# A change to a kernel

A Trainium2 kernel in raw Bass. Each change is traced through the code before it is run; then its result is given, and at the end why.

## The inputs

From the reference program:

~~~python
D_MODEL = 1024
BATCH = 1
SEQ = 1024
DEPTH = 1
DEC_BATCH = 8
DEC_SEQ = 1
PAST_LEN = 8192
PAGE_SIZE = 128
MIX_W = D_MODEL // 2
CHUNK = 128
A_GROUPS = 4
CONV_B = 3
POOL_WINDOWS = (2, 4, 8, 16)
POOL_CTX = 15
CONV_D = 31
N_BRANCH = 4
N_GROUPS_MOE = 4
EXPERTS_PER_GROUP = 8
N_EXPERTS = N_GROUPS_MOE * EXPERTS_PER_GROUP
TOP_K = 2
D_EXPERT = D_MODEL // 4
MOE_BLOCK = 128
EPS = 1e-6
D_IN = 2 * MIX_W + 3 * MIX_W + MIX_W + 2 * MIX_W + N_BRANCH * D_MODEL
SPLITS = (MIX_W, 2 * MIX_W, 3 * MIX_W, 4 * MIX_W, 5 * MIX_W, 6 * MIX_W, 7 * MIX_W, 8 * MIX_W)
kernel_name = 'hybrid_gmlp_conv_pool_conformer_hmoe_step'
~~~

The reference program's inputs, by name, type and shape:

~~~text
x_prompt: float32 [1, 1024, 1024]
x_sample: float32 [8, 1, 1024]
state_conv_b: float32 [1, 8, 2, 512]
state_pool: float32 [1, 8, 15, 512]
state_conv_d: float32 [1, 8, 30, 512]
c_prompt: float32 [1, 1024]
c_sample: float32 [8, 1024]
w_mod: float32 [1, 1024, 6144]
b_mod: float32 [1, 6144]
norm1_g: float32 [1, 1024]
norm2_g: float32 [1, 1024]
w_in: float32 [1, 1024, 8192]
a_ln_g: float32 [1, 512]
a_ln_b: float32 [1, 512]
a_ws: float32 [1, 4, 128, 128]
a_bs: float32 [1, 4, 128]
conv_b_w: float32 [1, 3, 512]
pool_w: float32 [1, 4, 128, 128]
pool_scale: float32 [1, 512]
conv_d_w: float32 [1, 31, 512]
conv_d_b: float32 [1, 512]
d_ln_g: float32 [1, 512]
d_ln_b: float32 [1, 512]
w_branch: float32 [1, 4, 512, 1024]
w_out: float32 [1, 1024, 1024]
w_rg: float32 [1, 1024, 4]
b_rg: float32 [1, 4]
w_re: float32 [1, 1024, 32]
b_re: float32 [1, 32]
w_eg: float32 [1, 32, 1024, 256]
w_eu: float32 [1, 32, 1024, 256]
w_ed: float32 [1, 32, 256, 1024]
final_g: float32 [1024]
~~~

## The kernel

This version passes the check below. Parts that the changes do not touch are left out, as marked.

~~~python
from contextlib import ExitStack
import numpy as np
import concourse.bass as bass
from concourse import mybir
F32 = mybir.dt.float32
F32R = mybir.dt.float32r
I32 = mybir.dt.int32
U32 = mybir.dt.uint32
ALU = mybir.AluOpType
ACT = mybir.ActivationFunctionType
AXX = mybir.AxisListType.X
P = 128
D = 1024
KD = D // P
LP = 1024
NS = 8
T = LP + NS
# ... lines 18 to 20 left out
KW = W // P
NV = 1 + NS
CD = 31
PC = 15
EPS = 1e-6
SLAB = 2 * D
TILES = LP // P + 1
NE = 32
NG = 4
FE = 256
BLOCKS = 50
MIN_BLOCKS = 18
NPAIR = 24
GUW = KD * 2 * FE
YB = 6
EW = GUW + 2 * D
GLW = CD - 1 + T
SW = T + 32
MIX_PAIRS = {"D": 4, "A": 2, "B": 6, "C": 2}
N_GROUPS = 2 * (sum(MIX_PAIRS.values()) + 4 * KD)
# ... lines 41 to 44 left out
def columns():
    at, where = 0, {}
# ... lines 47 to 51 left out
        where[name] = (at, at + n)
        at += n
    return where, at
COLS, SMALL = columns()
LOADED = COLS["modT"][0]
def early_columns():
    at, where = 0, {}
    for name, n in (("wv", KD * W), ("st_d", KW * NS * (CD - 1)), ("st_p", KW * NS * PC), ("alg", W),
                    ("alb", W), ("aws", KW * P), ("abs", KW * P), ("vs", W)):
        where[name] = (at, at + n)
# ... lines 62 to 67 left out
R3W = 535 + KD * 36
class Steps:
    def __init__(self, eng, sem):
        self.eng, self.sem, self.n = eng, sem, 0
    def link(self, ins):
        ins.then_inc(self.sem, 1)
        self.n = self.n + 1
        self.eng.wait_ge(self.sem, self.n)
# ... lines 76 to 78 left out
    def done(self, turns):
        self.n = self.base + turns * self.per
def evacuated(q):
    n = (6 if q % 2 == 0 else 4) + q // 2
    if q >= Q0["C"]:
        n += 1 + min(2, (q - Q0["C"]) // 2)
    return n
def build(nc, A, O):
    ctx = ExitStack()
# ... lines 88 to 145 stand in the diff
            return sm[:, a:b]
# ... lines 147 to 152 stand in the diff
        modT = c("modT").rearrange("p (n v) -> p n v", n=16)
        mod_rows = [S[:, at:at + 512] for at in (SW, SW + 512, 2 * SW + 512)]
        xT = G[:, 0:KD * T].rearrange("p (k t) -> p k t", k=KD)
        gl = G[:, 0:KW * GLW].rearrange("p (c t) -> p c t", c=KW)
        dc = G[:, KW * GLW:].rearrange("p (c t) -> p c t", c=KW)
        vn = G[:, KW * GLW:KW * GLW + 8 * W].rearrange("p (n c) -> p n c", n=8)
        mm = m[:, :].rearrange("p (k t) -> p k t", k=KD)
        yh = y_hi[:, :].rearrange("p (c t) -> p c t", c=KW)
        yl = y_lo[:, :].rearrange("p (c t) -> p c t", c=KW)
        yh3 = y_hi[:, :].rearrange("p (c a t) -> p c a t", c=KW, a=NT)
# ... lines 163 to 184 left out
        def sbf(n, off=0, width=T):
            return S[:, n * SW + off:n * SW + off + width]
# ... lines 187 to 194 left out
        zeros_ready, y_zero = sem("zeros_ready"), sem("y_zero")
# ... lines 196 to 222 left out
        hi_done = sem("hi_done")
        lo_done = sem("lo_done")
        grp = sem("grp")
        evac = [sem("evac0"), sem("evac1")]
# ... lines 227 to 239 left out
        ln_lo = sem("ln_lo")
        dve_step = sem("dve_step")
        stored = sem("stored")
        tails_b = sem("tails_b")
# ... lines 244 to 251 stand in the diff
        o_prod = sem("o_prod")
        o_read = sem("o_read")
        x1_done = sem("x1_done")
        x1_out = [sem("x1_out0"), sem("x1_out1")]
# ... lines 256 to 283 left out
        y1_in = [sem("y1_in%d" % j) for j in range(YB)]
        y2_in = [sem("y2_in%d" % j) for j in range(YB)]
        x1_in = [sem("x1_in%d" % j) for j in range(YB)]
# ... lines 287 to 290 left out
        out_st = [sem("out_st%d" % j) for j in range(YB)]
# ... lines 292 to 297 left out
        def tile_rows(t):
            return (t * P, P) if t < TILES - 1 else (LP, NS)
        def r(name):
            a, b = R3[name] if name in R3 else None
            return r3[:, a:b]
        def send(sp, t):
            at, n = tile_rows(t)
            sp.wait_ge(c_done, t + 1)
            sp.dma_start(O["y"][at:at + n, :], x1[0:n, t % YB, :]).then_inc(out_st[t % YB], 16)
        def load_x1(sp, t):
            at, n = tile_rows(t)
            sp.dma_start(x1[0:n, t % YB, :], x1d[at:at + n, :]).then_inc(x1_in[t % YB], 16)
        def load_rows(sp, dst, dst_s, vec, done):
# ... lines 311 to 318 stand in the diff
        @block.sync
        def _(sp):
            sp.dma_start(sm[:, 0:LOADED], A["small"]).then_inc(small_in, 16)
            def load_slab(j):
                sp.dma_start(slab[j], A["w_mod"][j]).then_inc(slab_in[j if j < 8 else j % 4], 16)
            sp.dma_start(xT, A["xT"]).then_inc(x_in, 16)
            for j in range(8):
                load_slab(j)
                if j == 6:
                    sp.dma_start(mod_const[:, :, :], A["mod_const"].rearrange("p (s n) -> p s n", s=4)).then_inc(const_in, 16)
            rawf = raw[:, :, :].rearrange("p a n -> p (a n)")
            sp.dma_start(m[:, 0:KD * W], A["early"][:, 0:KD * W]).then_inc(wv_in, 16)
            sp.dma_start(m[:, KD * W:EARLY_LOADED], A["early"][:, KD * W:]).then_inc(early_in, 16)
            sp.dma_start(rawf, A["w_mix"][0]).then_inc(raw_in, 16)
# ... lines 333 to 341 left out
            sp.dma_start(O["keep_b"], A["state_b"][:, 1:2, :]).then_inc(stored, 16)
            sp.dma_start(O["keep_p"], A["state_p"][:, 1:PC, :]).then_inc(stored, 16)
            sp.dma_start(O["keep_d"], A["state_d"][:, 1:CD - 1, :]).then_inc(stored, 16)
            pair, gpair = 0, 0
            for name in ("D", "A", "gA", "B", "gB", "C", "gC", "gD"):
                n = MIX_PAIRS.get(name, KD)
                src, at = (A["w_mix"], pair) if name in MIX_PAIRS else (A["w_gate"], gpair)
                q0 = Q0[name]
                width = src.shape[2]
                with sp.Fori(1 if name == "D" else 0, n) as i:
                    sp.wait_ge(hi_done, q0 + 2 * i)
                    sp.wait_ge(lo_done, q0 + 2 * i)
                    sp.dma_start(rawf[:, 0:width], src[bass.ds(at + i, 1)].rearrange("o p n -> (o p) n")
                                 ).then_inc(raw_in, 16)
                    if name not in MIX_PAIRS:
                        for a in range(2):
                            sp.dma_start(yd[bass.ds((i + (MIN_BLOCKS + gpair)) * P, P), a * 512:(a + 1) * 512],
                                         zeros[:, :]).then_inc(y_zero, 16)
# ... lines 360 to 363 left out
                if name == "D":
# ... lines 365 to 368 left out
                    sp.dma_start(O["v_s"], e("vs")[0:NS, :]).then_inc(stored, 16)
                if name == "gA":
                    sp.wait_ge(evac[0], evacuated(8))
                    sp.dma_start(O["tail_d"], gl[:, :, LP:LP + CD - 1 + NS]).then_inc(stored, 16)
            sp.wait_ge(tails_b, 1)
# ... lines 374 to 405 stand in the diff
                at, n = tile_rows(t)
                sp.wait_ge(x1_done, t + 1)
                sp.dma_start(x1d[at:at + n, :], xt[0:n, t % 2, :]).then_inc(x1_out[t % 2], 16)
                sp.wait_ge(h2_done, t + 1)
                sp.dma_start(h2d[at:at + n, :], h2[0:n, t % 2, :]).then_inc(h2_out[t % 2], 16)
                if t + 2 < TILES:
                    sp.wait_ge(x1_out[t % 2], 16 * (t // 2 + 1))
                    n2 = tile_rows(t + 2)[1]
                    sp.dma_start(xt[0:n2, t % 2, :], A["x_tok"][(t + 2) * P:(t + 2) * P + n2, :]
                                 ).then_inc(xt_in[t % 2], 16)
# ... lines 416 to 421 left out
            rest = sp.value_load(block_e[0:1, BLOCKS:BLOCKS + 1], min_val=0, max_val=NPAIR - 1)
            def load_experts(i, s, wait):
                ex = sp.value_load(block_e[0:1, bass.ds(2 * i + s, 1)], min_val=0, max_val=NE - 1)
                if wait:
                    sp.wait_ge(gu_prod, 2 * i + s - 1)
                sp.dma_start(we[:, s, 0:GUW], A["w_exp"][bass.ds(ex, 1), :, 0:GUW].rearrange("o p n -> (o p) n")
                             ).then_inc(we_in[s], 16)
                if wait:
                    sp.wait_ge(y_prod, 2 * i + s - 1)
                sp.dma_start(we[:, s, GUW:], A["w_exp"][bass.ds(ex, 1), :, GUW:].rearrange("o p n -> (o p) n")
# ... lines 432 to 442 stand in the diff
            for t in range(TILES):
                send(sp, t)
                if t >= 1 and t + YB - 1 < TILES:
                    sp.wait_ge(out_st[t - 1], 16)
                    load_x1(sp, t + YB - 1)
            for j in range(YB):
                sp.wait_ge(out_st[j], 16 * (2 if j + YB < TILES else 1))
            sp.wait_ge(stored, 16 * 7)
        @block.tensor
        def _(pe):
# ... lines 453 to 471 left out
            for t in range(TILES):
                at, n = tile_rows(t)
# ... lines 474 to 488 left out
            def group(q, s, before, rh, rl, nk):
                pe.wait_ge(hi_done, q + 1)
                pe.wait_ge(lo_done, q + 1)
# ... lines 492 to 512 left out
            for g in range(KW):
# ... lines 514 to 519 left out
                pe.wait_ge(evac[s], evacuated(q))
# ... lines 521 to 533 left out
            def ln_sums(which):
                pe.wait_ge(evac[which], evacuated(Q0["C"] + which) - 1)
# ... lines 536 to 544 left out
            for ch in range(KW):
# ... lines 546 to 552 left out
                group(q, ch % 2, evacuated(q), h3h, h3l, KD)
            pool_mix(2)
            group(Q0["gC"], 0, evacuated(Q0["gC"]), h3h, h3l, KD)
            pool_mix(3)
            pe.wait_ge(y_done, 3 * KW)
# ... lines 558 to 568 stand in the diff
                if t < 2:
                    pe.wait_ge(evac[t], evacuated(N_GROUPS - 2 + t) + 1)
# ... lines 571 to 577 stand in the diff
                mmi.then_inc(o_prod, 1)
            def turn_h2(t):
                at, n = tile_rows(t)
                pe.wait_ge(h2_done, t + 1)
                if t:
                    pe.wait_ge(h2T_done, t)
                for k in range(KD):
                    mmi = pe.transpose(ps[:, 4 + k // 4, (k % 4) * P:(k % 4) * P + n],
                                       h2[0:n, t % 2, k * P:(k + 1) * P], ident[0:n, 0:n])
                mmi.then_inc(h2_turned, 1)
            def logits(t):
                at, n = tile_rows(t)
# ... lines 590 to 595 stand in the diff
                mmi.then_inc(logit_prod, 1)
            for t in range(TILES + 2):
                if t < TILES:
                    project(t)
# ... lines 600 to 613 left out
            def turn(i, s, first=False):
# ... lines 615 to 662 left out
        def _(act):
            act.wait_ge(x_in, 16)
            act.wait_ge(small_in, 16)
            for k in range(KD):
                if k >= 2:
                    act.wait_ge(sq_added, max(1, k - 2))
                act.activation(sbf(k % 2), xT[:, k, :], ACT.Square).then_inc(sq_ready, 1)
            act.wait_ge(rstd_in, 1)
            act.activation(sbf(0), sbf(0), ACT.Sqrt).then_inc(rstd_ready, 1)
            act.wait_ge(h_f32, 1)
            act.activation(h_hi[:, :, LP:T], h_f[:, :, LP:T], ACT.Copy).then_inc(h_hi_done, 1)
            for k in range(KD):
                act.activation(h_hi[:, k, 0:LP], xT[:, k, 0:LP], ACT.Identity, bias=modT[:, k, 0:1],
                               scale=modT[:, 8 + k, 0:1]).then_inc(h_hi_done, 1)
                if k in (2, 5):
                    half = slice((k // 3) * KD * W // 2, (k // 3 + 1) * KD * W // 2)
                    act.wait_ge(wv_in, 16)
                    act.activation(y_hi[:, half], e("wv")[:, half], ACT.Copy).then_inc(wv_hi, 1)
            def split_hi(pr, s, wait=True):
                act.wait_ge(raw_in, 16 * (pr + 1))
                if wait:
                    act.wait_ge(grp, 2 * pr + s - 1)
                act.activation(w_hi[:, s, :, :].rearrange("p k n -> p (k n)"), raw[:, s, :], ACT.Copy
                               ).then_inc(hi_done, 1)
# ... lines 687 to 702 left out
            with act.Fori(0, 4) as i:
                split_hi(i + 1, 0)
                act.wait_ge(grp, 2 * i + 2)
                act.wait_ge(evac[0], evacuated(0) + i)
                act.activation(three(sbf(0)), pset(1), ACT.Sigmoid).then_inc(evac[1], 1)
                split_hi(i + 1, 1)
            for g in range(KW):
                q, s = Q0["A"] + g, g % 2
                act.wait_ge(grp, q + 1)
                if g < 2:
                    act.wait_ge(evac[0], evacuated(6) + 1)
                else:
                    act.wait_ge(y_done, g - 1)
                act.activation(smp[:, s, :], ps[:, 3 * s, 400:400 + NS], ACT.Identity, bias=c("bs00")[:, g:g + 1],
# ... lines 717 to 722 stand in the diff
                    act.wait_ge(grp, q0 + 2 * i + 1)
                    act.wait_ge(evac[1], evacuated(q0 + 1) + i)
                    act.activation(three(sbf(0)), pset(0), ACT.Sigmoid).then_inc(evac[0], 1)
                    if more:
                        split_hi(q0 // 2 + i + 1, 0)
# ... lines 728 to 737 stand in the diff
                act.wait_ge(grp, q + 1)
                if j % 3 == 0:
                    act.wait_ge(evac[(q - 2) % 2] if j else evac[1], evacuated(q - 2) + 1 if j else evacuated(q - 1) + 1)
                    act.activation(three(sbf(0)), pset(s), ACT.Copy).then_inc(evac[s], 1)
# ... lines 742 to 746 left out
            for ch in range(KW):
# ... lines 748 to 751 left out
                act.wait_ge(grp, q + 1)
# ... lines 753 to 756 left out
                act.activation(three(sbf(0, PC)), pset(s), ACT.Copy).then_inc(evac[s], 1)
# ... lines 758 to 762 left out
            gates("gC")
            act.wait_ge(ln_y, KW)
            act.wait_ge(grp, Q0["gD"])
# ... lines 766 to 786 stand in the diff
            def h2_columns(t):
                n = tile_rows(t)[1]
                act.wait_ge(h2_turned, t + 1)
                if t:
                    act.wait_ge(logit_prod, t)
                act.activation(h2T[:, :, 0:n].rearrange("p (a k) n -> p a k n", a=2),
                               ps[:, 4:6, :].rearrange("p a (k n) -> p a k n", k=4)[:, :, :, 0:n], ACT.Copy
                               ).then_inc(h2T_done, 1)
            def exponentials(t):
                n = tile_rows(t)[1]
                act.wait_ge(gexp_in, t + 1)
                act.activation(rt[0:n, 60:64], rt[0:n, 0:4], ACT.Exp, bias=rt[0:n, 142:143],
                               accum_out=rt[0:n, 143:144]).then_inc(gexp_done, 1)
                act.wait_ge(eexp_in, t + 1)
                act.activation(rt[0:n, 145:146], rt[0:n, 144:145], ACT.Exp).then_inc(eexp_done, 1)
# ... lines 802 to 809 left out
            act.wait_ge(y_zero, 16 * 2 * (BLOCKS - MIN_BLOCKS))
# ... lines 811 to 817 left out
            def silu(b, s, used=True):
# ... lines 819 to 821 left out
                act.activation(sg[:, :], ps[:, 2 + s, 0:FE], ACT.Silu).then_inc(silu_done, 1)
            def store(b, s):
                act.wait_ge(y_copied, b + 1)
                act.dma_start(yd[bass.ds(b * P, P), :], yb[:, s, :]).then_inc(y_out[s], 16)
# ... lines 826 to 840 left out
            def scale_y1(t):
                n, j = tile_rows(t)[1], t % YB
                act.wait_ge(y1_in[j], 16 * (t // YB + 1))
# ... lines 844 to 846 left out
            for t in range(TILES + 1):
# ... lines 848 to 854 left out
                if t:
                    n, v = tile_rows(t - 1)[1], 2 * ((t - 1) % 2) + 1
                    act.wait_ge(c_var, t)
                    act.activation(cs[0:n, v:v + 1], cs[0:n, v:v + 1], ACT.Sqrt).then_inc(c_rstd, 1)
        @block.gpsimd
        def _(pool):
            pool.memset(zeros[:, :], 0.0).then_inc(zeros_ready, 1)
# ... lines 862 to 869 left out
            def split_lo(pr, s, wait=True):
                pool.wait_ge(raw_in, 16 * (pr + 1))
                pool.wait_ge(hi_done, 2 * pr + s + 1)
                if wait:
                    pool.wait_ge(grp, 2 * pr + s - 1)
                pool.tensor_tensor(w_lo[:, s, :, :].rearrange("p k n -> p (k n)"), raw[:, s, :],
                                   w_hi[:, s, :, :].rearrange("p k n -> p (k n)").bitcast(F32), ALU.subtract
                                   ).then_inc(lo_done, 1)
            pool.wait_ge(mod_ready, 3)
            split_lo(0, 0, False)
            split_lo(0, 1, False)
# ... lines 881 to 897 stand in the diff
            pool.wait_ge(h2_out[0], 16 * 5)
            pool.wait_ge(h2_out[1], 16 * 4)
            for ch in range(2):
                for t in range(TILES):
                    n = tile_rows(t)[1]
                    j = ch * TILES + t
                    pool.indirect_dma_start(
                        tabd, bass.IndirectOffsetOnAxis(ap=slots[0:n, j:j + 1].bitcast(U32), axis=0),
                        tokid[0:n, t:t + 1], None).then_inc(ids_done, 16)
            pool.wait_ge(ids_done, 16 * 2 * TILES)
            rest = pool.value_load(block_e[0:1, BLOCKS:BLOCKS + 1], min_val=0, max_val=NPAIR - 1)
            def gather(i, s, used=True):
# ... lines 910 to 912 left out
                pool.dma_start(idx[:, s:s + 1], tabd[bass.ds(b * P, P), :]).then_inc(idx_in[s], 16)
# ... lines 914 to 928 left out
            for t in range(TILES):
                n, s = tile_rows(t)[1], t % YB
                if t >= YB:
                    pool.wait_ge(c_done, t - YB + 1)
# ... lines 933 to 939 left out
        def _(dve):
            steps = Steps(dve, dve_step)
            link = steps.link
            SUB, ADD, MUL = ALU.subtract, ALU.add, ALU.mult
            tt, ts, stt, cp = dve.tensor_tensor, dve.tensor_scalar, dve.scalar_tensor_tensor, dve.tensor_copy
            for k in range(1, KD):
# ... lines 946 to 948 left out
                tt(sbf(2), sbf(0 if k == 1 else 2), sbf(k % 2), ADD).then_inc(sq_added, 1)
# ... lines 950 to 954 left out
            for k in range(KD):
                tt(xT[:, k, :], xT[:, k, :], sbf(0), MUL).then_inc(scaled, 1)
            def modulation(s, scale):
                R, at = mod_rows[s], slice(scale, scale + 64)
# ... lines 959 to 961 left out
                dve.engine_nop().then_inc(mod_ready, 1)
# ... lines 963 to 972 left out
            tt(hs, hs, modT[:, 0:8, 1:NV], ADD).then_inc(h_f32, 1)
            for k in range(KD):
# ... lines 975 to 978 left out
                tt(h_lo[:, k, :], hk, h_hi[:, k, :].bitcast(F32), SUB).then_inc(h_lo_done, 1)
# ... lines 980 to 998 left out
            for ch in range(KW):
                scr = sbf(2, 0, NS * (CD - 1)).rearrange("p (b l) -> p b l", b=NS)
                link(tt(scr, st_d[:, ch], cdw[:, ch, 0:CD - 1].unsqueeze(1).to_broadcast([P, NS, CD - 1]), MUL))
                link(dve.tensor_reduce(dsums[:, ch, :], scr, AXX, ADD))
                link(dve.tensor_reduce(psums[:, ch, :], st_p[:, ch, :, PC + 1 - 2 ** (ch + 1):PC], AXX, ADD))
            link(dve.memset(gl[:, :, 0:CD - 1], 0.0))
            with dve.Fori(0, 4) as i:
                dve.wait_ge(evac[1], evacuated(1) + 1 + i)
# ... lines 1007 to 1013 stand in the diff
                q, s = Q0["A"] + g, g % 2
                dve.wait_ge(gate_prod, g + 1)
                if g:
                    dve.wait_ge(y_done, g)
                tt(sbf(2, 0, LP).rearrange("p (a n t) -> p a n t", a=2, n=4), ps[:, 6:8, :].rearrange("p a (n t) -> p a n t", n=4),
                   abs_[:, g, :].unsqueeze(1).unsqueeze(1).to_broadcast([P, 2, 4, P]), ADD).then_inc(gate_read, 1)
                dve.wait_ge(gate_read, g + 1)
                dve.wait_ge(evac[s], evacuated(q) + 1)
                link(tt(sbf(2, 0, LP), sbf(2, 0, LP), sbf(s, 0, LP), MUL))
# ... lines 1023 to 1029 left out
            def first_tap(ch):
                link(ts(dc[:, ch, 0:LP], gl[:, ch, 0:LP], cdw[:, ch, 0:1], c("cdb")[:, ch:ch + 1], MUL, ADD))
                link(stt(dc[:, ch, LP:T], gl[:, ch, GLW - NS:GLW], cdw[:, ch, CD - 1:CD], dsums[:, ch, :], MUL, ADD))
                link(ts(dc[:, ch, LP:T], dc[:, ch, LP:T], c("cdb")[:, ch:ch + 1], None, ADD))
            def merge(name, i, j):
                q0 = Q0[name]
                dve.wait_ge(grp, q0 + 2 * i + 2)
                dve.wait_ge(evac[0], evacuated(q0) + i + 1)
                mj = mm[:, bass.ds(j, 1), :].rearrange("p o t -> p (o t)")
                if name == "gA":
                    tt(three(mj), pset(1), three(sbf(0)), MUL).then_inc(evac[1], 1)
# ... lines 1041 to 1050 stand in the diff
                    merge(name, i, i)
                    for k in range(4):
                        for ch in chunks:
                            tap(ch, 1 + 4 * i + k)
                steps.done(KD - 1)
                merge(name, KD - 1, KD - 1)
# ... lines 1057 to 1061 left out
            for ch in range(KW):
                q = Q0["B"] + 3 * ch
                cx, o = sbf(1, 0, T + 2), sbf(2)
                dve.wait_ge(grp, q + 2)
                dve.wait_ge(evac[q % 2], evacuated(q) + 1)
                s = (q + 1) % 2
                tt(three(cx[:, 2:]), pset(s), three(sbf(0)), MUL).then_inc(evac[s], 1)
                dve.wait_ge(evac[s], evacuated(q + 1) + 1)
# ... lines 1070 to 1078 left out
                dve.wait_ge(grp, q + 3)
                tt(three(o), pset(s), three(o), MUL).then_inc(evac[s], 1)
                dve.wait_ge(evac[s], evacuated(q + 2) + 1)
                split_y(ch, o)
            dve.wait_ge(y_done, 2 * KW)
            dve.engine_nop().then_inc(tails_b, 1)
            gates("gB", (2, 3))
            dve.wait_ge(stored, 16 * 5)
            dve.engine_nop().then_inc(ln_in, 1)
            dve.wait_ge(ln_prod, KW)
            ts(three(ln_row(0)), pset(0), 1.0 / W, None, MUL).then_inc(evac[0], 1)
            dve.wait_ge(evac[0], evacuated(Q0["C"]))
            for ch in range(KW):
                tt(dc[:, ch, :], dc[:, ch, :], ln_row(0), SUB).then_inc(ln_mean, 1)
            dve.wait_ge(ln_prod, 2 * KW)
            ts(three(ln_row(1)), pset(1), 1.0 / W, EPS, MUL, ADD).then_inc(evac[1], 1)
            dve.wait_ge(evac[1], evacuated(Q0["C"] + 1))
            dve.reciprocal(ln_row(1), ln_row(1)).then_inc(ln_rstd, 1)
            dve.memset(sbf(0, 0, PC), 0.0).then_inc(gap_zero, 1)
            X = PC + LP
            for ch in range(KW):
                q, s = Q0["C"] + ch, ch % 2
                x0 = sbf(0, 0, PC + T)
                dve.wait_ge(evac[s], evacuated(q) + 1)
                if ch:
                    dve.wait_ge(y_done, 2 * KW + ch)
                src, width = x0, 1
                for d in range(ch + 1):
                    dst = sbf(1 + d % 2, 0, PC + T)
                    lo = 2 * width - 1
                    link(tt(dst[:, lo:X], src[:, lo:X], src[:, lo - width:X - width], ADD))
                    src, width = dst, 2 * width
# ... lines 1111 to 1116 left out
                stt(p[:, X:X + NS], p[:, X:X + NS], 1.0 / width, x0[:, X:X + NS], MUL, SUB).then_inc(pooled, 1)
# ... lines 1118 to 1120 left out
                dve.wait_ge(evac[s], evacuated(q) + 2)
                split_y(ch, o)
            dve.wait_ge(y_done, 3 * KW)
            dve.engine_nop().then_inc(tails_p, 1)
            dve.wait_ge(ln_mean, KW)
            dve.wait_ge(ln_rstd, 2)
            for ch in range(KW):
                tt(dc[:, ch, :], dc[:, ch, :], ln_row(1), MUL).then_inc(ln_norm, 1)
            gates("gC")
            for ch in range(KW):
# ... lines 1131 to 1142 stand in the diff
            link(dve.memset(slots[:, :], 0))
            link(dve.memset(rt[:, 40:48], -3.0e38))
            two = lambda ap: ap.rearrange("p (a n) -> p a n", a=2)
# ... lines 1146 to 1151 stand in the diff
                    dve.wait_ge(h2_out[s], 16 * (t // 2))
                    dve.wait_ge(h2_turned, t - 1)
                tt(two(h2[0:n, s, :]), ps[0:n, 2 * s:2 * s + 2, :], two(R[0:n, 0, :]), MUL).then_inc(o_read, 1)
                dve.wait_ge(o_read, t + 1)
                dve.wait_ge(xt_in[s], 16 * (t // 2 + 1))
                tt(xt[0:n, s, :], h2[0:n, s, :], xt[0:n, s, :], ADD).then_inc(x1_done, 1)
                dve.wait_ge(x1_sq, t + 1)
                dve.wait_ge(x1_done, t + 1)
                link(ts(z[:, 141:142], z[:, 140:141], 1.0 / D, EPS, MUL, ADD))
# ... lines 1161 to 1163 left out
                tt(h2[0:n, s, :], h2[0:n, s, :], R[0:n, 2, :], ADD).then_inc(h2_done, 1)
            def route(t):
# ... lines 1166 to 1182 left out
                tt(z[:, 144:145], z[:, 105:106], z[:, 104:105], SUB).then_inc(eexp_in, 1)
# ... lines 1184 to 1283 left out
def kernel(**inputs):
# ... lines 1285 to 1308 left out
    mod_const = np.zeros((4, 32, 4, 512), f)
# ... lines 1310 to 1325 left out
    for ch in range(KW):
        order += [ga + ch * P, gg + ch * P]
    order += [u + ch * P for ch in range(KW)]
    for ch in range(KW):
# ... lines 1330 to 1347 left out
    arrays = dict(
        small=small, xT=chan(x, KD), early=early,
        w_mod=kmaj(a["w_mod"][0]).reshape(P, KD, 3, SLAB).transpose(2, 1, 0, 3).reshape(24, P, SLAB),
        mod_const=mod_const.reshape(P, -1), w_mix=w_mix, w_gate=w_gate,
        w_out=kmaj(a["w_out"][0]), x_tok=x, routing=routing,
        tokid=(np.arange(P)[:, None] + P * np.arange(TILES)[None, :]).astype(np.int32),
# ... lines 1354 to 1359 left out
    A = {k: nc.dram_tensor(k, v.shape, mybir.dt.from_np(v.dtype), kind="ExternalInput").ap() for k, v in arrays.items()}
# ... lines 1361 to 1371 left out
~~~

## The check

Each version is built for the chip and then run in the instruction-level simulator with its race detector on. The run must end, and the outputs must be finite and agree with the reference within bounds. A version can fail by a data race, a semaphore race, a deadlock, NaN or inf, wrong values, a read of memory that it has not written, or a refusal by the build. The simulator fills memory that was never written with NaN and refuses most reads of bytes that still belong to an earlier tile.

## Change 1, to the kernel above

~~~diff
--- before.py
+++ after.py
@@ -88,58 +88,49 @@
     with ctx:
         def sem(name):
             return ctx.enter_context(nc.semaphore(name))
-        sm = ctx.enter_context(nc.sbuf_tensor("sm", [P, SMALL], F32))
-        with ExitStack() as c0:
-            h_area = c0.enter_context(nc.sbuf_tensor("h_area", [P, 2, KD * T], F32))
-            c0.enter_context(nc.sbuf_tensor("below_w_lo", [P, 2 * KW * T + 4 * KD * P], F32))
-            mod_const = c0.enter_context(nc.sbuf_tensor("mod_rows_const", [P, 4, 512], F32))
-        with ExitStack() as ch:
-            h_hi = ch.enter_context(nc.sbuf_tensor("h_hi", [P, KD, T], F32R))
-            h_lo = ch.enter_context(nc.sbuf_tensor("h_lo", [P, KD, T], F32R))
-            with ExitStack() as c1:
-                y_hi = c1.enter_context(nc.sbuf_tensor("y_hi", [P, KW * T], F32R))
-                y_lo = c1.enter_context(nc.sbuf_tensor("y_lo", [P, KW * T], F32R))
-                raw = c1.enter_context(nc.sbuf_tensor("raw", [P, 2, KD * P], F32))
-                w_hi = c1.enter_context(nc.sbuf_tensor("w_hi", [P, 2, KD, P], F32R))
-                w_lo = c1.enter_context(nc.sbuf_tensor("w_lo", [P, 2, KD, P], F32R))
-                G = c1.enter_context(nc.sbuf_tensor("G", [P, KW * GLW + KW * T], F32))
-                S = c1.enter_context(nc.sbuf_tensor("S", [P, 3 * SW], F32))
-                zeros = c1.enter_context(nc.sbuf_tensor("zeros", [P, 512], F32))
-                m = c1.enter_context(nc.sbuf_tensor("m", [P, KD * T], F32))
-            with ExitStack() as c2:
-                wo_hi = c2.enter_context(nc.sbuf_tensor("wo_hi", [P, KD, D], F32R))
-                wo_lo = c2.enter_context(nc.sbuf_tensor("wo_lo", [P, KD, D], F32R))
-                wo_raw = c2.enter_context(nc.sbuf_tensor("wo_raw", [P, 2, D], F32))
-                xt = c2.enter_context(nc.sbuf_tensor("xt", [P, 2, D], F32))
-                h2 = c2.enter_context(nc.sbuf_tensor("h2", [P, 2, D], F32))
-                h2T = c2.enter_context(nc.sbuf_tensor("h2T", [P, KD, P], F32))
-                sq = c2.enter_context(nc.sbuf_tensor("sq", [P, D], F32))
-                rows = c2.enter_context(nc.sbuf_tensor("rows", [P, 3, D], F32))
-                rows_s = c2.enter_context(nc.sbuf_tensor("rows_s", [P, 3, D], F32))
-                r3 = c2.enter_context(nc.sbuf_tensor("r3", [P, R3W], F32))
-                MK = c2.enter_context(nc.sbuf_tensor("MK", [P, 3, TILES * NE], F32))
-                rt = c2.enter_context(nc.sbuf_tensor("rt", [P, 160], F32))
-                ri = c2.enter_context(nc.sbuf_tensor("ri", [P, 16], U32))
-                wts = c2.enter_context(nc.sbuf_tensor("wts", [P, 2, TILES], F32))
-                slots = c2.enter_context(nc.sbuf_tensor("slots", [P, 2 * TILES], I32))
-                tokid = c2.enter_context(nc.sbuf_tensor("tok_ids", [P, TILES], I32))
-                zero_ids = c2.enter_context(nc.sbuf_tensor("zero_ids", [P, BLOCKS], I32))
-                table = c2.enter_context(nc.sbuf_tensor("table", [P, BLOCKS], I32))
-                block_e = c2.enter_context(nc.sbuf_tensor("block_e", [P, BLOCKS + 2], I32))
-                cmp_ = c2.enter_context(nc.sbuf_tensor("cmp", [P, BLOCKS * NE], F32))
+        def tensor(name, shape, dtype=F32, where=ctx):
+            return where.enter_context(nc.sbuf_tensor(name, shape, dtype))
+        sm = tensor("sm", [P, SMALL])
+        wts = tensor("wts", [P, 2, TILES])
+        slots = tensor("slots", [P, 2 * TILES], I32)
+        block_e = tensor("block_e", [P, BLOCKS + 2], I32)
         with ExitStack() as c3:
-            we = c3.enter_context(nc.sbuf_tensor("we", [P, 2, EW], F32))
-            xg = c3.enter_context(nc.sbuf_tensor("xg", [P, 2, D], F32))
-            xgT = c3.enter_context(nc.sbuf_tensor("xgT", [P, 2, KD, P], F32))
-            idx = c3.enter_context(nc.sbuf_tensor("idx", [P, 2], I32))
-            sg = c3.enter_context(nc.sbuf_tensor("sg", [P, FE], F32))
-            hm = c3.enter_context(nc.sbuf_tensor("hm", [P, FE], F32))
-            hmT = c3.enter_context(nc.sbuf_tensor("hmT", [P, 2, P], F32))
-            yb = c3.enter_context(nc.sbuf_tensor("yb", [P, 2, D], F32))
-            g2r = c3.enter_context(nc.sbuf_tensor("g2r", [P, 2, D], F32))
-            fg = c3.enter_context(nc.sbuf_tensor("fg", [P, D], F32))
-            x1 = c3.enter_context(nc.sbuf_tensor("x1", [P, YB, D], F32))
-            cs = c3.enter_context(nc.sbuf_tensor("cs", [P, 8], F32))
+            we = tensor("we", [P, 2, EW], F32, c3)
+            xg = tensor("xg", [P, 2, D], F32, c3)
+            xgT = tensor("xgT", [P, 2, KD, P], F32, c3)
+            idx = tensor("idx", [P, 2], I32, c3)
+            sg = tensor("sg", [P, FE], F32, c3)
+            hm = tensor("hm", [P, FE], F32, c3)
+            hmT = tensor("hmT", [P, 2, P], F32, c3)
+            yb = tensor("yb", [P, 2, D], F32, c3)
+            g2r = tensor("g2r", [P, 2, D], F32, c3)
+            fg = tensor("fg", [P, D], F32, c3)
+            x1 = tensor("x1", [P, YB, D], F32, c3)
+            cs = tensor("cs", [P, 8], F32, c3)
+        def area(name, width, *holders):
+            out = []
+            for tensors in holders:
+                with ExitStack() as held:
+                    out += [tensor(*t, held) for t in tensors]
+            tensor(name, [P, width])
+            return out
+        h_area, h_hi, h_lo, wo_hi, wo_lo = area(
+            "area_h", 2 * KD * T, [("h_f32_area", [P, 2, KD * T], F32)],
+            [("h_hi", [P, KD, T], F32R), ("h_lo", [P, KD, T], F32R)],
+            [("wo_hi", [P, KD, D], F32R), ("wo_lo", [P, KD, D], F32R)])
+        y_hi, y_lo, xt, h2, turn, MK, rt, ri, r3, tokid, zero_ids = area(
+            "area_y", 2 * KW * T, [("y_hi", [P, KW * T], F32R), ("y_lo", [P, KW * T], F32R)],
+            [("xt", [P, 2, D], F32), ("h2", [P, 2, D], F32), ("turn", [P, 2 * D], F32),
+             ("MK", [P, 3, TILES * NE], F32), ("rt", [P, 160], F32), ("ri", [P, 16], U32), ("r3", [P, R3W], F32),
+             ("tok_ids", [P, TILES], I32), ("zero_ids", [P, BLOCKS], I32)])
+        raw = tensor("raw", [P, 2, KD * P])
+        _, mod_const, w_hi, w_lo, rows = area(
+            "area_w", 4 * KD * P, [("below_mod_const", [P, 2 * KD * P], F32), ("mod_rows_const", [P, 4, 512], F32)],
+            [("w_hi", [P, 2, KD, P], F32R), ("w_lo", [P, 2, KD, P], F32R)], [("rows", [P, 3, D], F32)])
+        G, m_hi = area("area_G", KW * GLW + KW * T, [("G", [P, KW * GLW + KW * T], F32)], [("m_hi", [P, KD, T], F32R)])
+        S = tensor("S", [P, 3 * SW])
+        zeros = tensor("zeros", [P, 512])
+        m, m_lo = area("area_m", KD * T, [("m", [P, KD * T], F32)], [("m_lo", [P, KD, T], F32R)])
         ps = ctx.enter_context(nc.psum_tensor("ps", [P, 8, 512], F32))
         def c(name):
             a, b = COLS[name]
@@ -147,6 +138,11 @@
         def e(name):
             a, b = ECOLS[name]
             return m[:, a:b]
+        h2T = turn[:, 0:D].rearrange("p (k n) -> p k n", k=KD)
+        sq = turn[:, D:2 * D]
+        cmp_ = turn[:, 0:BLOCKS * NE]
+        rows_s = S[:, 0:3 * D].rearrange("p (j n) -> p j n", j=3)
+        wo_raw = [raw[:, 0, :], raw[:, 1, :], S[:, 2 * SW:2 * SW + D]]
         h_f = h_area[:, 1, :].rearrange("p (k t) -> p k t", k=KD)
         ident, ones = c("ident"), c("ones")
         cT = c("cT").rearrange("p (k v) -> p k v", k=KD)
@@ -244,8 +240,10 @@
         tails_p = sem("tails_p")
         m_ready = sem("m_ready")
         m_hi_done, m_lo_done = sem("m_hi_done"), sem("m_lo_done")
-        wo_in = [sem("wo_in0"), sem("wo_in1")]
-        wo_hi_done, wo_lo_done = sem("wo_hi_done"), sem("wo_lo_done")
+        wo_in = [sem("wo_in%d" % j) for j in range(3)]
+        wo_hi_done = sem("wo_hi_done")
+        wo_lo_done = [sem("wo_lo_even"), sem("wo_lo_odd")]
+        rows_s_in = sem("rows_s_in")
         r3_in = sem("r3_in")
         rows_in = sem("rows_in")
         xt_in = [sem("xt_in0"), sem("xt_in1")]
@@ -311,8 +309,10 @@
             by_vector = modd.rearrange("s (j v) n -> s v j n", v=32)
             halves = slice(2 * (vec % 2), 2 * (vec % 2) + 2)
             two_ = lambda ap: ap.rearrange("p (a n) -> p a n", a=2)
-            sp.dma_start(two_(dst), by_vector[vec // 2, 0, halves, :].partition_broadcast(P)).then_inc(done, 16)
-            sp.dma_start(two_(dst_s), by_vector[vec // 2, 1:NV, halves, :]).then_inc(done, 16)
+            if dst is not None:
+                sp.dma_start(two_(dst), by_vector[vec // 2, 0, halves, :].partition_broadcast(P)).then_inc(done, 16)
+            if dst_s is not None:
+                sp.dma_start(two_(dst_s), by_vector[vec // 2, 1:NV, halves, :]).then_inc(done, 16)
         def pooled_in(ch):
             return 2 if ch % 2 == 0 else 1
         block = ctx.enter_context(nc.Block())
@@ -374,32 +374,33 @@
             sp.dma_start(O["tail_b"], tail_b).then_inc(stored, 16)
             sp.wait_ge(tails_p, 1)
             sp.dma_start(O["tail_p"], tail_p).then_inc(stored, 16)
-            sp.wait_ge(evac[1], evacuated(N_GROUPS - 1) + 1)
+            def load_wo(k):
+                if k >= 3:
+                    for a in range(2):
+                        sp.wait_ge(wo_lo_done[a], (k - 1 - a) // 2)
+                sp.dma_start(wo_raw[k % 3], A["w_out"][:, k, :]).then_inc(wo_in[k % 3], 16)
+            def load_x(t):
+                at, n = tile_rows(t)
+                sp.dma_start(xt[0:n, t % 2, :], A["x_tok"][at:at + n, :]).then_inc(xt_in[t % 2], 16)
+            sp.wait_ge(hi_done, N_GROUPS)
+            sp.wait_ge(lo_done, N_GROUPS)
+            for k in range(3):
+                load_wo(k)
             sp.wait_ge(grp, N_GROUPS)
-            sp.wait_ge(stored, 16 * 7)
-            def load_wo(i, s):
-                sp.dma_start(wo_raw[:, s, :], A["w_out"][:, bass.ds(2 * i + s, 1), :].rearrange("p o n -> p (o n)")
-                             ).then_inc(wo_in[s], 16)
-            def load_x(t, s):
-                at, n = t * P, P
-                sp.dma_start(xt[:, s, :], A["x_tok"][bass.ds(at, n), :]).then_inc(xt_in[s], 16)
-            for s in range(2):
-                load_wo(0, s)
-            with sp.Fori(1, KD // 2) as i:
-                for s in range(2):
-                    sp.wait_ge(wo_hi_done, 2 * i + s - 1)
-                    sp.wait_ge(wo_lo_done, 2 * i + s - 1)
-                    load_wo(i, s)
-            load_x(0, 0)
-            load_x(1, 1)
-            sp.wait_ge(m_lo_done, KD)
-            sp.wait_ge(m_hi_done, KD)
-            sp.wait_ge(y_zero, 16 * 2 * (BLOCKS - MIN_BLOCKS))
             sp.wait_ge(mod_stored, 32)
-            for j, vec in enumerate((0, 2, 1)):
-                load_rows(sp, rows[:, j, :], rows_s[0:NS, j, :], vec, rows_in)
+            vectors = (0, 2, 1)
+            load_x(0)
+            for k in range(3, KD):
+                if k < 6:
+                    load_rows(sp, rows[:, k - 3, :], None, vectors[k - 3], rows_in)
+                load_wo(k)
+            load_x(1)
             sp.dma_start(r3[:, :], A["routing"]).then_inc(r3_in, 16)
             sp.dma_start(tokid[:, :], A["tokid"]).then_inc(r3_in, 16)
+            sp.wait_ge(wo_lo_done[0], KD // 2)
+            sp.wait_ge(m_lo_done, KD)
+            for j, vec in enumerate(vectors):
+                load_rows(sp, None, rows_s[0:NS, j, :], vec, rows_s_in)
             sp.wait_ge(table_zero, 1)
             sp.dma_start(tabd.rearrange("(p b) o -> p (b o)", p=P), zero_ids[:, :]).then_inc(table_out, 16)
             for t in range(TILES):
@@ -432,11 +433,13 @@
                              ).then_inc(wd_in[s], 16)
             for s in range(2):
                 load_experts(0, s, False)
+            for s in range(2):
+                load_experts(1, s, True)
             load_rows(sp, g2r[:, 0, :], g2r[0:NS, 1, :], 3, g2_in)
             sp.dma_start(fg[:, :], A["final_g"]).then_inc(fg_in, 16)
             for t in range(YB):
                 load_x1(sp, t)
-            with sp.Fori(1, NPAIR) as i:
+            with sp.Fori(2, NPAIR) as i:
                 with sp.If(i < rest + 1):
                     for s in range(2):
                         load_experts(i, s, True)
@@ -558,11 +561,6 @@
             group(Q0["gC"] + 1, 1, evacuated(Q0["gC"] + 1), yh3, yl3, KW)
             pairs_of("gC", 1)
             pairs_of("gD")
-            pe.wait_ge(r3_in, 32)
-            pe.wait_ge(wo_hi_done, KD)
-            pe.wait_ge(wo_lo_done, KD)
-            pe.wait_ge(m_hi_done, KD)
-            pe.wait_ge(m_lo_done, KD)
             def project(t):
                 at, n = tile_rows(t)
                 b = 2 * (t % 2)
@@ -571,7 +569,10 @@
                 else:
                     pe.wait_ge(o_read, t - 1)
                 for k in range(KD):
-                    for x, (l, w) in enumerate(((h_hi, wo_hi), (h_hi, wo_lo), (h_lo, wo_hi))):
+                    if t == 0:
+                        pe.wait_ge(wo_lo_done[k % 2], k // 2 + 1)
+                        pe.wait_ge(m_lo_done, k + 1)
+                    for x, (l, w) in enumerate(((m_hi, wo_hi), (m_hi, wo_lo), (m_lo, wo_hi))):
                         for a in range(2):
                             mmi = pe.matmul(ps[0:n, b + a, :], l[:, k, at:at + n], w[:, k, a * 512:(a + 1) * 512],
                                             start=(k == 0 and x == 0), stop=(k == KD - 1 and x == 2))
@@ -590,6 +591,8 @@
                 pe.wait_ge(h2T_done, t + 1)
                 if t:
                     pe.wait_ge(logit_read, t)
+                else:
+                    pe.wait_ge(r3_in, 32)
                 for k in range(KD):
                     mmi = pe.matmul(ps[0:n, 6, 0:36], h2T[:, k, 0:n], r("wr").rearrange("p (k n) -> p k n", k=KD)[:, k, :],
                                     start=(k == 0), stop=(k == KD - 1))
@@ -717,6 +720,10 @@
                                scale=c("ws00")[:, g:g + 1])
                 act.activation(three(sbf(s)), pset(s), ACT.Gelu_apprx_tanh).then_inc(evac[s], 1)
                 split_hi(q // 2 + 1, s)
+            def merged_hi(j):
+                act.wait_ge(m_ready, j + 1)
+                act.activation(m_hi[:, bass.ds(j, 1), :].rearrange("p o t -> p (o t)"),
+                               mm[:, bass.ds(j, 1), :].rearrange("p o t -> p (o t)"), ACT.Copy).then_inc(m_hi_done, 1)
             def gates(name):
                 q0 = Q0[name]
                 def pair(i, more=True):
@@ -728,10 +735,16 @@
                         act.wait_ge(grp, q0 + 2 * i + 2)
                         split_hi(q0 // 2 + i + 1, 1)
                 act.wait_ge(y_done, KW * (1 + "ABCD".index(name[1])))
-                with act.Fori(0, KD if name != "gD" else KD - 1) as i:
+                if name != "gD":
+                    with act.Fori(0, KD) as i:
+                        pair(i)
+                    return
+                pair(0)
+                with act.Fori(1, KD - 1) as i:
                     pair(i)
-                if name == "gD":
-                    pair(KD - 1, False)
+                    merged_hi(i - 1)
+                pair(KD - 1, False)
+                merged_hi(KD - 2)
             gates("gA")
             for j in range(3 * KW):
                 q, s = Q0["B"] + j, j % 2
@@ -766,21 +779,15 @@
             for ch in range(KW):
                 act.activation(yh[:, ch, :], dc[:, ch, :], ACT.Copy).then_inc(ln_y, 1)
             gates("gD")
-            act.wait_ge(m_ready, 1)
+            act.wait_ge(grp, N_GROUPS - 1)
             for k in range(KD):
-                act.activation(h_hi[:, k, :], mm[:, k, :], ACT.Copy).then_inc(m_hi_done, 1)
-            def split_wo(i, s):
-                act.wait_ge(wo_in[s], 16 * (i + 1))
-                act.activation(wo_hi[:, bass.ds(2 * i + s, 1), :].rearrange("p o n -> p (o n)"), wo_raw[:, s, :], ACT.Copy
-                               ).then_inc(wo_hi_done, 1)
-            with act.Fori(0, KD // 2) as i:
-                for s in range(2):
-                    split_wo(i, s)
+                if k == 2:
+                    merged_hi(KD - 1)
+                act.wait_ge(wo_in[k % 3], 16 * (k // 3 + 1))
+                act.activation(wo_hi[:, k, :], wo_raw[k % 3], ACT.Copy).then_inc(wo_hi_done, 1)
             def normalise(t):
                 n, s = tile_rows(t)[1], t % 2
                 act.wait_ge(x1_done, t + 1)
-                if t == 0:
-                    act.wait_ge(r3_in, 32)
                 act.activation(sq[0:n, :], xt[0:n, s, :], ACT.Square, accum_out=rt[0:n, 140:141]).then_inc(x1_sq, 1)
                 act.wait_ge(x1_var, t + 1)
                 act.activation(rt[0:n, 141:142], rt[0:n, 141:142], ACT.Sqrt).then_inc(x1_rstd, 1)
@@ -881,17 +888,10 @@
             with pool.Fori(1, N_GROUPS // 2) as i:
                 for s in range(2):
                     split_lo(i, s)
-            def split_wo_lo(i, s):
-                pool.wait_ge(wo_in[s], 16 * (i + 1))
-                pool.wait_ge(wo_hi_done, 2 * i + s + 1)
-                pool.tensor_tensor(wo_lo[:, bass.ds(2 * i + s, 1), :].rearrange("p o n -> p (o n)"), wo_raw[:, s, :],
-                                   wo_hi[:, bass.ds(2 * i + s, 1), :].rearrange("p o n -> p (o n)").bitcast(F32),
-                                   ALU.subtract).then_inc(wo_lo_done, 1)
-            with pool.Fori(0, KD // 2) as i:
-                for s in range(2):
-                    split_wo_lo(i, s)
-            pool.wait_ge(m_hi_done, KD)
-            pool.wait_ge(m_lo_done, KD)
+            for k in range(0, KD, 2):
+                pool.wait_ge(wo_hi_done, k + 1)
+                pool.tensor_tensor(wo_lo[:, k, :], wo_raw[k % 3], wo_hi[:, k, :].bitcast(F32), ALU.subtract
+                                   ).then_inc(wo_lo_done[0], 1)
             pool.memset(zero_ids[:, :], 0).then_inc(table_zero, 1)
             pool.wait_ge(slots_done, 1)
             pool.wait_ge(table_out, 16)
@@ -1007,7 +1007,7 @@
                 tt(three(gl[:, bass.ds(i, 1), CD - 1:].rearrange("p o t -> p (o t)")), pset(0), three(sbf(0)), MUL
                    ).then_inc(evac[0], 1)
             dve.wait_ge(evac[0], evacuated(8))
-            def split_y(ch, src, only_lo=False):
+            def split_y(ch, src):
                 link(cp(yh[:, ch, :], src))
                 tt(yl[:, ch, :], src, yh[:, ch, :].bitcast(F32), SUB).then_inc(y_done, 1)
             for g in range(KW):
@@ -1041,10 +1041,25 @@
                 else:
                     tt(three(sbf(1)), pset(1), three(sbf(0)), MUL).then_inc(evac[1], 1)
                     dve.wait_ge(evac[1], evacuated(q0 + 1) + i + 1)
-                    link(tt(mj, mj, sbf(1), ADD))
+                    if name == "gD":
+                        tt(mj, mj, sbf(1), ADD).then_inc(m_ready, 1)
+                        dve.wait_ge(m_ready, j + 1)
+                    else:
+                        link(tt(mj, mj, sbf(1), ADD))
+            def merged_lo(j):
+                dve.wait_ge(m_hi_done, j + 1)
+                one = lambda ap: ap[:, bass.ds(j, 1), :].rearrange("p o t -> p (o t)")
+                tt(one(m_lo), one(mm), one(m_hi).bitcast(F32), SUB).then_inc(m_lo_done, 1)
             def gates(name, chunks=()):
                 for ch in chunks:
                     first_tap(ch)
+                if name == "gD":
+                    merge(name, 0, 0)
+                    with dve.Fori(1, KD) as i:
+                        merge(name, i, i)
+                        merged_lo(i - 1)
+                    merged_lo(KD - 1)
+                    return
                 adds = 0 if name == "gA" else 1
                 with dve.Fori(0, KD - 1) as i:
                     steps.loop(i, 0, adds + 4 * len(chunks))
@@ -1131,12 +1146,10 @@
                 dve.wait_ge(ln_y, KW + ch + 1)
                 tt(yl[:, ch, :], dc[:, ch, :], yh[:, ch, :].bitcast(F32), SUB).then_inc(y_done, 1)
             gates("gD")
-            dve.engine_nop().then_inc(m_ready, 1)
-            for k in range(KD):
-                dve.wait_ge(m_hi_done, k + 1)
-                tt(h_lo[:, k, :], mm[:, k, :], h_hi[:, k, :].bitcast(F32), SUB).then_inc(m_lo_done, 1)
-            dve.wait_ge(m_lo_done, KD)
-            dve.wait_ge(rows_in, 16 * 6)
+            for k in range(1, KD, 2):
+                dve.wait_ge(wo_hi_done, k + 1)
+                tt(wo_lo[:, k, :], wo_raw[k % 3], wo_hi[:, k, :].bitcast(F32), SUB).then_inc(wo_lo_done[1], 1)
+            dve.wait_ge(rows_in, 16 * 3)
             dve.wait_ge(r3_in, 32)
             M1, M2, MS = (MK[:, j, :].rearrange("p (t e) -> p t e", t=TILES) for j in range(3))
             link(dve.memset(MK[:, :, (TILES - 1) * NE:], 0.0))
@@ -1146,6 +1159,8 @@
             def residual(t):
                 n, s = tile_rows(t)[1], t % 2
                 R = rows if t < TILES - 1 else rows_s
+                if t == TILES - 1:
+                    dve.wait_ge(rows_s_in, 16 * 3)
                 z = rt[0:n, :]
                 dve.wait_ge(o_prod, t + 1)
                 if t >= 2:
~~~

### Trace

1. Hunks in order.
 - Allocation: `c3` is opened right after `sm`, `wts`, `slots`, `block_e`. `area()` then overlays `area_h`, `area_y`, `area_w`, `area_G`, `area_m`. `table` is gone.
 - Views: `h2T`, `sq`, `cmp_` come from `turn`, `rows_s` from `S[:, 0:3*D]`, and `wo_raw` is `raw` 0, `raw` 1, `S[:, 2*SW:2*SW+D]`.
 - Semaphores: three `wo_in`, `wo_lo_done` even/odd, `rows_s_in`.
 - `load_rows`: either destination may be None.
 - sync: `load_wo(k)` rotates three buffers, `rows` loads are interleaved, `rows_s` comes last; `load_experts(1, ...)` moves before `g2r` and `x1`.
 - tensor: per-k waits in `project(0)`, operands `m_hi`/`m_lo`, and the `r3_in` wait moves to logits.
 - scalar: `merged_hi` inside gD, then the unrolled `wo_hi`.
 - gpsimd: even `wo_lo`.
 - vector: `merged_lo`, gD loop, odd `wo_lo`, `rows_in` 48, `rows_s_in` wait at the last tile.

2. Do the overlays fit? In words:
 - `area_h` is 16512, and wo needs 16384.
 - `area_y` is 8256; its second holder needs 6144+864+160+16+823+9+50 = 8066.
 - `area_w` is 4096; rows needs 3072.
 - `area_G` is 4*1062+4*1032 = 8376; `m_hi` needs 8256.
 - The old chain summed to the same 51248 words, so growth is 88 words. `SMALL` is left out, so the total cannot be formed. Nothing printed shows an overflow.

3. Is `h_hi`/`h_lo` still being read when `wo_hi` is written? ACT does `wait_ge(grp, N_GROUPS - 1)`. Of the gate groups, the even ones use h, as `group(Q0["gC"], 0, ..., h3h, h3l, KD)` shows, and the odd ones use `yh3`. Count N_GROUPS-1 covers the last even group. The body of `pairs_of` is left out. Both `wo_lo` writers wait on `wo_hi_done`, which follows that wait. This closes on the printed pattern.

4. Can the gD pipeline deadlock?
 - First trip: DVE merge 0 raises `m_ready` to 1. ACT pair 1 needs only PE counts, `raw_in` and `evac[1]` from merge 0, then `merged_hi(0)` needs `m_ready` 1. DVE merge 1 uses the sigmoid of pair 1, and `merged_lo(0)` needs `m_hi_done` 1.
 - Middle, i=4: `merged_hi(3)` needs 4, which was raised before DVE began merge 4.
 - Last: ACT pair 7, `merged_hi(6)`, wo 0 and 1, then `merged_hi(7)`. `merged_lo(7)` waits for 8. Wo 0 and 1 need only the first two loads, which have no DVE wait.
 No cycle exists here.

5. Is the in-place `m_lo` over `m` safe? `merged_lo(j)` reads and writes the same columns after `m_hi_done` j+1, so ACT has read them. The preceding add is completed by `dve.wait_ge(m_ready, j + 1)`. `m_hi` lands on gl/dc, whose DVE uses precede gates("gD"). The placement of `tail_b` and `tail_p` is left out, so their earlier release is undecided.

6. Are the first three wo loads safe? sync waits `hi_done` and `lo_done` at N_GROUPS, so `raw` is free. `wo_raw[2]` is words 2128 to 3152 of S, in `sbf(2)`. gD merges use only `sbf(0)` and `sbf(1)`, and the final split in ACT's pair 6 follows DVE's `evac[1]` from gD merge 5. This is ordered.

7. Does reuse of the three wo buffers hold?
 - k=3 takes buffer 0 from wo 0: even count ≥ 1.
 - k=4 takes buffer 1 from wo 1: odd count ≥ (4-2)//2 = 1.
 - k=5 takes buffer 2 from wo 2: even count ≥ 2.
 - k=6 takes buffer 0 from wo 3: odd count ≥ 2.
 - k=7 takes buffer 1 from wo 4: even count ≥ 3, odd ≥ 2.
 Each matches the previous reader, and `wo_in` has one load in flight per buffer. Wo 5 is in buffer 2 and no later `load_wo` reuses it, so nothing in this sequence waits for its reader.

8. Who reads wo 5, and what overwrites buffer 2 next? The odd loop on DVE, `for k in range(1, KD, 2)`, issues `tt(wo_lo[:, k, :], wo_raw[k % 3], ...)`. At k=5 that is `wo_raw[2]`, S words 2128..3152, and it raises `wo_lo_done[1]` to 3. Then sync writes `rows_s[0:NS, j, :]`. Row 2 covers S words 2048..3072 on partitions 0..7. The overlap is words 2128..3072 on those 8 partitions.

9. Is the DVE read of step 8 ordered before that DMA? The waits ahead of it are `sp.wait_ge(wo_lo_done[0], KD // 2)` and `sp.wait_ge(m_lo_done, KD)`.
 - Even count 4 means Pool did k=0,2,4,6. Pool k=6 needs `wo_hi_done` 7, hence ACT k=6, hence `load_wo(6)`, hence odd count 2 only (k=1, 3).
 - `m_lo_done` 8 comes from `merged_lo(7)`, before DVE's odd loop starts.
 - `load_wo(7)` asks odd ≥ 2 as well. `load_x(1)`, `r3` and `tokid` add no wait.
 Nothing waits for odd count 3, so DVE's k=5 subtraction may still be reading while the DMA writes. ACT's read of the same buffer is covered by `wo_hi_done`; DVE's is not.

10. Could some engine order supply it? DVE and the sync DMA queue are separate, and the Trainium skill's "Architecture — The Big Picture" says engines run in parallel and synchronise only through semaphores. DVE will often be finished by the time Pool ends k=6, but that is timing rather than an edge.

11. Remaining overlays. `rows` over `w_hi`/`w_lo` follows `sp.wait_ge(grp, N_GROUPS)`. `zero_ids` over `y_lo` follows `wo_hi_done` 7, which descends from the load issued after that grp wait. MK follows `rows_in`, also after it.

12. The c3 overlay: `x1` spans words 22280..28424 over MK, rt, r3, tokid, raw and rows, among others. `load_experts(1, 0, True)` waits `gu_prod` 1, which needs a gather after `ids_done`. So tokid and routing uses are finished. `cmp_` over `h2T`/`sq` follows the last logits and `x1_sq`, as far as the printed lines show.

13. Weighing: the overlays, the pipeline and the buffer rotation hold. The one missing edge is DVE's odd k=5 read of `wo_raw[2]` against the `rows_s` row 2 DMA, absent on every schedule as an ordering even when the times do not overlap. A detector working from semaphore order should report it as a data race before any value check.

Verdict before the run: it fails with a data race (chance of passing: 10 in 100).

### Result

The version failed with a data race.

~~~text
RaceCondition: Single-core race (core 0)
WRITE(S) without proper synchronization with prior op READ(S) which is DVE instruction #440, but this WRITE is only synchronized with DVE instructions through #439. The current op is SDMA packets on HWDGE queue of SP (qSPDynamicHW) engines 0,1,2,3,4,5,6,7 (#165 on engine 0).
Prior Instruction I-5451 : DVE TensorTensor wait:S[wo_hi_done]>=6 out=[dt.float32r@wo_lo_set+5120:[[8192, 128], [1, 1024]]] in=[dt.float32@S_set+2128:[[3192, 128], [1, 1024]], dt.float32@wo_hi_set+5120:[[8192, 128], [1, 1024]]] op=AluOpType.subtract  update:S[wo_lo_odd]++1
Current Instruction I-355 :  SP DMACopy out=[dt.float32@S_set+2048:[[3192, 8], [512, 2], [1, 512]]] in=[dt.float32@mod_scratch_set+33280:[[512, 8], [16384, 2], [1, 512]]] queue=qSPDynamicHW mode=Copy oob_is_err=True cce_op=AluOpType.bypass single_packet=False ant_dge_precooked=True  update:S[rows_s_in]+=16
~~~

## Trying a fix

Steps 8 and 9 found this. DVE #440 is the k=5 subtraction, reading `S_set+2128` after `wo_hi_done>=6`; the SP DMA writes `rows_s` row 2 at `S_set+2048`. It needs odd count 3. Waiting for all four gives sync the final count and covers both DMA halves.

~~~diff
--- before.py
+++ after.py
@@ -398,5 +398,6 @@
             sp.dma_start(r3[:, :], A["routing"]).then_inc(r3_in, 16)
             sp.dma_start(tokid[:, :], A["tokid"]).then_inc(r3_in, 16)
-            sp.wait_ge(wo_lo_done[0], KD // 2)
+            for a in range(2):
+                sp.wait_ge(wo_lo_done[a], KD // 2)
             sp.wait_ge(m_lo_done, KD)
             for j, vec in enumerate(vectors):
~~~

DVE raises `wo_lo_odd` to 4 before waiting for `rows_in`, and its k=7 subtraction needs only `load_wo(7)` and ACT, both independent of the `rows_s` loads. The wait therefore orders the k=5 read without a cycle, and no storage changes. The remaining risk is a second race hidden by this one, likely where the `tail_b` or `tail_p` storage, or the c3 overlays, rest on left-out lines. Chance of passing: 82 in 100.

The patched version passed the check.

The run confirms the cure: with the wait for all four odd slices, the check finds no race and no deadlock; the patched version was not run on a chip. Count 3 would cover the k=5 read. The fourth also holds the `rows_s` loads behind the k=7 subtraction, which reads `raw` 1 and not S; that ordering is not needed for this race, and no part of the change is taken back. The forecast's doubt about the tail storage and c3 rested on left-out lines; the check reported nothing there.

## Why change 1 failed

The deciding rule, in the Trainium skill's page "Architecture — The Big Picture", is that engines are ordered only by semaphores, so a DMA whose destination is laid over a buffer must be ordered after each engine's last read of it. Before the change `rows_s` and `wo_raw` were separate tensors in `c2`, so no such wait was needed.

A chip is exposed too: a DMA that arrives first corrupts `wo_lo` slice 5 on partitions 0 to 7. That loss is not run.

The trace in hindsight. The verdict before the run was right, and for the reported cause. Steps 8 and 9 decided it, and both hold. Step 12's `x1` range of 22280 to 28424 rests on a guess: the printed shapes sum to 22274 to 28418, and the padding of `idx` is not printed. Steps 3, 5 and 12 rested partly on left-out lines (`pairs_of`, the tail placement, later readers), and step 2 could not form the total. The patched version, which adds one wait, settles for the check the doubts on space, the deadlock and the other overlays. No second fault showed.

To carry over. When a staging buffer is laid over a later DMA destination and its readers are split between two engines with separate counters, check that the DMA is ordered after each engine's last read, directly or through a chain of waits. The waits that guard reuse within the rotation do not cover the last use of a buffer that is not loaded again.
